# A change to a kernel

A Trainium2 kernel in raw Bass. Each change is traced through the code before it is run; then its result is given, and at the end why.

## The inputs

From the reference program:

~~~python
D_MODEL = 2048
BATCH = 1
SEQ = 256
DEPTH = 1
HEAD_DIM = 128
N_ATTN_HEADS = 8
ATTN_WIDTH = N_ATTN_HEADS * HEAD_DIM
CONV_WIDTH = D_MODEL - ATTN_WIDTH
CONV_GROUPS = CONV_WIDTH // HEAD_DIM
CONV_KSIZE = 3
IN_PROJ_WIDTH = 3 * ATTN_WIDTH + 3 * CONV_WIDTH
MOBA_BLOCK = 256
MOBA_TOPK = 3
QUERY_CHUNK = 32
ROPE_THETA = 10000.0
N_MEM = 256
N_XATTN_HEADS = 4
XATTN_HEAD_DIM = 128
XATTN_WIDTH = N_XATTN_HEADS * XATTN_HEAD_DIM
D_FF = -(-(8 * D_MODEL) // (3 * 256)) * 256
EPS = 1e-6
kernel_name = "hymba_moba_shortconv_hybrid_layer"
_drawn_inputs = setup_inputs
def setup_inputs(seed: int = 0) -> dict:
    key = jax.random.key(seed)
    ks = jax.random.split(key, 24)
    f32 = jnp.float32
    def nrm(k, shape, fan_in):
        return jax.random.normal(k, shape, f32) * (fan_in ** -0.5)
    def gain(k, shape):
        return 1.0 + 0.02 * jax.random.normal(k, shape, f32)
    x = jax.random.normal(ks[0], (BATCH, SEQ, D_MODEL), f32)
    mem = jax.random.normal(ks[1], (BATCH, N_MEM, D_MODEL), f32)
    offset = jax.random.randint(ks[2], (BATCH, 1), 0, SEQ, dtype=jnp.int32)
    positions = (offset + jnp.arange(SEQ, dtype=jnp.int32)[None, :]).astype(jnp.int32)
    return {
        "x": x,
        "mem": mem,
        "positions": positions,
        "g_mix": gain(ks[3], (DEPTH, D_MODEL)),
        "w_in": nrm(ks[4], (DEPTH, D_MODEL, IN_PROJ_WIDTH), D_MODEL),
        "w_conv": nrm(ks[5], (DEPTH, CONV_KSIZE, CONV_WIDTH), CONV_KSIZE),
        "b_conv": 0.02 * jax.random.normal(ks[6], (DEPTH, CONV_WIDTH), f32),
        "g_attn_out": gain(ks[7], (DEPTH, ATTN_WIDTH)),
        "g_conv_out": gain(ks[8], (DEPTH, CONV_WIDTH)),
        "w_out": nrm(ks[9], (DEPTH, D_MODEL, D_MODEL), D_MODEL),
        "g_xattn": gain(ks[10], (DEPTH, D_MODEL)),
        "g_mem": gain(ks[11], (DEPTH, D_MODEL)),
        "w_xq": nrm(ks[12], (DEPTH, D_MODEL, XATTN_WIDTH), D_MODEL),
        "w_xkv": nrm(ks[13], (DEPTH, D_MODEL, 2 * XATTN_WIDTH), D_MODEL),
        "w_xo": nrm(ks[14], (DEPTH, XATTN_WIDTH, D_MODEL), XATTN_WIDTH),
        "g_ffn": gain(ks[15], (DEPTH, D_MODEL)),
        "w_gate": nrm(ks[16], (DEPTH, D_MODEL, D_FF), D_MODEL),
        "w_up": nrm(ks[17], (DEPTH, D_MODEL, D_FF), D_MODEL),
        "w_down": nrm(ks[18], (DEPTH, D_FF, D_MODEL), D_FF),
        "g_final": gain(ks[19], (D_MODEL,)),
    }
def setup_inputs(seed=0):
    import zlib
    import numpy as np
    out = dict(_drawn_inputs(seed))
    spreads = {}
    factors = {'b_conv': 4.653,
     'g_attn_out': 5.348,
     'g_conv_out': 5.672,
     'g_xattn': 8.0,
     'g_mem': 8.0,
     'g_ffn': 4.932,
     'g_final': 2.91}
    for name, (base, spread) in spreads.items():
        noise = np.random.default_rng([zlib.crc32(name.encode()), seed]).standard_normal(out[name].shape)
        drawn = base * np.exp(spread * noise) if base else spread * noise
        out[name] = __import__('jax').numpy.asarray(drawn.astype(out[name].dtype))
    for name, factor in factors.items():
        out[name] = (out[name] * factor).astype(out[name].dtype)
    return out
~~~

## The kernel

This version passes the check below. Parts that the changes do not touch are left out, as marked.

~~~python
from contextlib import ExitStack
import numpy as np
import concourse.bass as bass
from concourse import mybir
D = 2048
SEQ = 256
P = 128
TT = SEQ // P
NH = 8
HD = 128
AW = NH * HD
CW = D - AW
CB = CW // HD
NXH = 4
XW = NXH * HD
FF = -(-(8 * D) // (3 * 256)) * 256
EPS = 1e-6
SCALE = HD ** -0.5
GC = 512
KS = 2
KD = D // P
SPG = KD // KS
RING = 4
LEAD = 2
G_V = 0
G_QK = G_V + AW // GC
G_C = G_QK + 2 * AW // GC
G_X = G_C + 2 * CW // GC
G_KX = G_X + CW // GC
G_OUT = G_KX + XW // GC
G_XQ = G_OUT + D // GC
G_VX = G_XQ + XW // GC
G_XO = G_VX + XW // GC
G_FF = G_XO + D // GC
NFC = FF // GC
G_DN = G_FF + 2 * NFC
J_XO = G_XO * SPG
SXO = XW // (KS * P)
J_FF = J_XO + SXO * (D // GC)
J_DN = J_FF + 2 * NFC * SPG
SDN = FF // (KS * P)
STEPS = J_DN + SDN * (D // GC)
QUADS = 3
QUAD_PARTS = 4
QUAD_AT = (3, 9, 14)
CHUNK_RAW = 2 * SPG
CHUNK = CHUNK_RAW + QUADS * (QUAD_PARTS - 2)
GATE_STEPS = {0: 3, 1: 4, 2: 5, 7: 6, 8: 7}
UP_STEPS = {13: 3, 18: 4, 19: 5, 20: 6, 21: 7}
RAW_DONE = (1, 2, 3, None, 6, 8, 9, None, 12, 14, None, 17, 19, 20, 21, 22)
SUMMED = {3: 3, 7: 6, 10: 9}
V_DN = J_FF + NFC * CHUNK
EXTRA = V_DN - J_DN
VSTEPS = STEPS + EXTRA
UNITS_AT, P1_AT, COMBINED, SILU_AT = 2, 17, 18, 21
PAIR = 2
C_MIX, C_XATTN, C_MEM, C_FFN = 0, KD, 2 * KD, 3 * KD
C_ATTN = 4 * KD
C_CONV = C_ATTN + NH
C_WC = C_CONV + CB
C_BC = C_WC + 3 * CB
NPAR = C_BC + CB
U_H2, U_H3, U_FF = 0, SPG, 2 * SPG
CONV_START = {(G_X + 1) * SPG + 4 + 2 * b: b for b in range(CB)}
CONV_BANKS = (6, 7, 4, 5)
X_LOAD, X_SQUARES, FIRST_OUT = 3, (9, 11), 13
MEM_LOAD, MEM_SQUARES = 13, (20, 22)
ANGLES, TABLES = (11, 12, 13, 14, 15), 18
LINE = 512
ACT_PIECES, DVE_PIECES = ((0, 384), (384, 768)), ((768, 1408), (1408, 2048))
MASKED = -3.0e38
ROUND = 1.5 * 2.0 ** 23
SPLIT = 2.0 ** 11
WARM = 13
PAIRED = 3
V_STEPS = ([(g, s) for s in range(PAIRED) for g in range(2)] +
           [(g, s) for g in range(2) for s in range(PAIRED, SPG)])
X_AT = {V_STEPS.index((0, s)): s for s in range(1, SPG)}
V0_END = V_STEPS.index((0, SPG - 1)) + 1
def two_pi_parts():
    parts, rest = [], 2.0 * np.pi
    for _ in range(4):
        unit = 2.0 ** (np.floor(np.log2(abs(rest))) - 11)
        parts.append(float(np.round(rest / unit) * unit))
        rest -= parts[-1]
    return parts
def build(nc, stream, x, xT, mem, memT, params, pos, inv_freq, g_final, out):
    f32, f32r, i32 = mybir.dt.float32, mybir.dt.float32r, mybir.dt.int32
    ALU, ACT, AX = mybir.AluOpType, mybir.ActivationFunctionType, mybir.AxisListType
    ds = bass.ds
    ctx = ExitStack()
    with ctx:
        top = nc.sbuf_base if isinstance(nc.sbuf_base, int) else nc.sbuf_base()
        place = [-(-top // 64) * 64]
        def sb(name, shape, dt=f32, at=None):
            size = 4 * int(np.prod(shape[1:]))
            spot = place if at is None else at
            line = LINE if size >= LINE else 64
            where = -(-spot[0] // line) * line
            spot[0] = where + -(-size // 64) * 64
            return nc.alloc_sbuf_tensor_at(name, shape, dt, offset=where)
        def next_line():
            place[0] = -(-place[0] // LINE) * LINE
            return place[0]
        def sem(name):
            return ctx.enter_context(nc.semaphore(name))
# ... lines 107 to 111 left out
        ahi = sb("ahi", [P, KD, SEQ], f32r)
        gfin = sb("gfin", [P, D], at=[next_line()])
        alo = sb("alo", [P, KD, SEQ], f32r)
# ... lines 115 to 189 left out
        sfh = sb("sfh", [P, 3, QUADS, P], f32r, at=fat)
        sfl = sb("sfl", [P, 3, QUADS, P], f32r, at=fat)
        form_at = [fat[0] - 2 * 3 * QUADS * P * 4 - 4 * 3 * TT * GC]
        araw = sb("araw", [P, QUADS, KS, TT, P], at=form_at)
        asum = sb("asum", [P, QUAD_PARTS, QUADS, P], at=form_at)
        assert form_at[0] <= fat[0] - 2 * 3 * QUADS * P * 4
        assert fat[0] <= nc.sbuf_usable_end, (fat[0], nc.sbuf_usable_end)
        ps = ctx.enter_context(nc.psum_tensor("ps", [P, 8, GC], f32))
# ... lines 198 to 214 left out
        unit_T, unit_hi, unit_lo = sem("unit_T"), sem("unit_hi"), sem("unit_lo")
# ... lines 216 to 229 left out
        conv_spread = sem("conv_spread")
        conv_norm, conv_hi, merged_conv = sem("conv_norm"), sem("conv_hi"), sem("merged_conv")
        pad_ready = sem("pad_ready")
        q2_T, q2T_ready = sem("q2_T"), [sem("q2T_by_act"), sem("q2T_by_dve")]
        xs_ready, xmax, xneg, xexp = sem("xs_ready"), sem("xmax"), sem("xneg"), sem("xexp")
        xrec, xnorm, xp_T = sem("xrec"), sem("xnorm"), sem("xp_T")
        xpT_ready = [sem("xpT_by_act"), sem("xpT_by_dve")]
        xo_ready, xo_hi, xo_lo = sem("xo_ready"), sem("xo_hi"), sem("xo_lo")
        part_ready, fsum_ready, fvar_ready, frstd_ready = (
            sem(n) for n in ("part_ready", "fsum_ready", "fvar_ready", "frstd_ready"))
        added = sem("added")
        s_sums, s_made, s_hi, s_lo = (sem(n) for n in ("s_sums", "s_made", "s_hi", "s_lo"))
        w_sums, combined, silu_ready, up_sums = (sem(n) for n in ("w_sums", "combined", "silu_ready", "up_sums"))
        p1_copied = sem("p1_copied")
        gained = [sem("gained0"), sem("gained1")]
        final_ready, stored = [sem("final_by_act"), sem("final_by_dve")], sem("stored")
        early_sum, last_squares = sem("early_sum"), sem("last_squares")
        block = ctx.enter_context(nc.Block())
        def conv_blocks(j, later):
            return [CONV_START[j - later]] if j - later in CONV_START else []
        def tile_pair(buf, j):
            return buf[:, j % RING, :]
        def loaded_by(j, it):
            return 16 * (j // RING + 1) + it * (16 // RING)
        def await_out(eng, g, gi=0):
            eng.wait_ge(evacuated[g % 2], gi + (g // 2 + 1))
        def gain(col):
            return par[:, ds(col, 1)]
        def unit_bank(u):
            return 6 if u % 2 == 0 else 7 if u < U_FF - 1 else 1
        def chunk_place(c, p):
            c, p = c + p // CHUNK, p % CHUNK
            v = J_FF + c * CHUNK + p
            for n, at in enumerate(QUAD_AT):
                if at <= p < at + QUAD_PARTS:
                    return v, J_FF + c * CHUNK_RAW + at - 2 * n, QUADS * c + n, p - at
            before = sum(p >= at + QUAD_PARTS for at in QUAD_AT)
            return v, J_FF + c * CHUNK_RAW + p - 2 * before, None, None
        @block.sync
        def _(sp):
# ... lines 270 to 286 left out
            with sp.Fori(0, NFC) as ci:
                for n in range(CHUNK_RAW):
                    done = RAW_DONE[n - RING]
                    if done is None:
                        sp.wait_ge(w_sums, ci * (3 * QUADS) + SUMMED[n - RING])
                    else:
                        sp.wait_ge(lo_ready, ci * CHUNK + (J_FF + done - (CHUNK if n < RING else 0)))
# ... lines 294 to 316 left out
            def root(n):
                pool.wait_ge(var_ready, n + 1)
                nc.gpsimd.tensor_tensor(rstd[:, n, :], vpe[:, n, :], mhalf[:], ALU.pow).then_inc(rstd_ready, 1)
            def rope(h, parity):
                src = proj[:, :, ds(AW + h * (2 * HD), 2 * HD)].rearrange("p t (q f) -> p t q f", q=2)
                lo_half, hi_half = src[:, :, :, 0:HD // 2], src[:, :, :, HD // 2:HD]
                pool.wait_ge(rope_done, 2 * h)
                for n, (a, b) in enumerate(((lo_half, cos), (hi_half, sin), (hi_half, cos), (lo_half, sin))):
                    nc.gpsimd.tensor_tensor(rtmp[:, n], a, b[:], ALU.mult).then_inc(rope_products, 1)
                pool.wait_ge(rope_products, 4 * h + 4)
                dst = qkr[:, parity]
                nc.gpsimd.tensor_tensor(dst[:, :, :, 0:HD // 2], rtmp[:, 0], rtmp[:, 1], ALU.subtract).then_inc(rope_done, 1)
                nc.gpsimd.tensor_tensor(dst[:, :, :, HD // 2:HD], rtmp[:, 2], rtmp[:, 3], ALU.add).then_inc(rope_done, 1)
            def head_root(h):
                pool.wait_ge(o_var, h + 1)
                nc.gpsimd.tensor_tensor(orstd, ovar, mhalf[:], ALU.pow).then_inc(o_rstd, 1)
# ... lines 333 to 361 left out
        def _(pe):
            def tile_product(j, n, k, hi, lo, t, parity, start, stop):
                bank = ps[:, 2 * parity + t, :]
                w_h, w_l = (tile_pair(b, j)[:, n * GC:(n + 1) * GC] for b in (whi, wlo))
                a_h, a_l = (b[:, k, t * P:(t + 1) * P] for b in (hi, lo))
                nc.tensor.matmul(bank, lhsT=a_h, rhs=w_h, start=start, stop=False)
                nc.tensor.matmul(bank, lhsT=a_h, rhs=w_l, start=False, stop=False)
                return nc.tensor.matmul(bank, lhsT=a_l, rhs=w_h, start=False, stop=stop)
            def step(j, it, k, hi, lo, parity, first, last, token_tiles=range(TT)):
                pe.wait_ge(lo_ready, it + (j + 1))
                for t in token_tiles:
                    for n in range(KS):
                        opens = first[t] if isinstance(first, tuple) else first
                        done = tile_product(j, n, k + n, hi, lo, t, parity, opens and n == 0, last and n == KS - 1)
                    if last and t == 0:
                        done.then_inc(tile0_done, 1)
                if TT - 1 in token_tiles:
                    done.then_inc(step_used, 1)
            def bank_free(g, gi=0):
                if g >= 2:
                    pe.wait_ge(evacuated[g % 2], gi + (g // 2))
            def group_step(g, s, hi, lo, it=0, gi=0, n_steps=SPG, j0=None):
                j = (g * SPG if j0 is None else j0) + s
                if s == 0:
                    bank_free(g, gi)
                step(j, it, KS * s, hi, lo, g % 2, s == 0, s == n_steps - 1)
            def unit(u, src, k):
                bank = ps[:, unit_bank(u), :].rearrange("p (k t) -> p k t", k=KS)
                for n in range(KS):
                    for t in range(TT):
                        done = nc.tensor.transpose(bank[:, n, t * P:(t + 1) * P],
                                                   src[:, t, (k + n) * P:(k + n + 1) * P], ident[:])
                done.then_inc(unit_T, 1)
# ... lines 395 to 457 left out
            def conv_front(b):
                await_out(pe, G_X + b // 4)
                bank = CONV_BANKS[b % 4]
                if b == 3:
                    pe.wait_ge(merged_attn, NH)
                if b >= 4:
                    pe.wait_ge(conv_norm, b - 3)
                for n, c in enumerate(((G_X - G_V) * GC, (G_X - G_V) * GC - CW)):
                    for t in range(TT):
                        done = nc.tensor.transpose(ps[:, bank, (n * TT + t) * P:(n * TT + t + 1) * P],
                                                   proj[:, t, c + b * P:c + (b + 1) * P], ident[:])
                done.then_inc(conv_T, 1)
            def conv_sums(b):
                pe.wait_ge(conv_sq, b + 1)
                for t in range(TT):
                    done = nc.tensor.matmul(ps[:, CONV_BANKS[b % 4], SEQ + t:SEQ + t + 1],
                                            lhsT=csq[:, b % 4, t * P:(t + 1) * P], rhs=ones[:, 0:1], start=True, stop=True)
                done.then_inc(conv_ss, 1)
            def conv_spreading(b):
                pe.wait_ge(conv_root, b + 1)
                for t in range(TT):
                    done = nc.tensor.transpose(ps[:, CONV_BANKS[b % 4], t * P:(t + 1) * P],
                                               crstd[:, b, t:t + 1].to_broadcast([P, P]), ident[:])
                done.then_inc(conv_spread, 1)
            def conv_beside(j):
                for b in conv_blocks(j, 4):
                    conv_spreading(b)
                for b in conv_blocks(j, 2):
                    conv_sums(b)
                for b in conv_blocks(j, 0):
                    conv_front(b)
# ... lines 489 to 559 left out
                    if m == 0:
                        pe.wait_ge(xpT_ready[h % 2], h // 2 + 1)
                    done = nc.tensor.matmul(ps[:, 4 + h, 0:SEQ], lhsT=vx[:, m, h * HD:(h + 1) * HD], rhs=xpT[:, h, m, :],
                                            start=m == 0, stop=m == TT - 1)
                    if m == TT - 1:
                        done.then_inc(xo_ready, 1)
            for g in range(G_XO, G_FF):
                for s in range(SXO):
                    if g > G_XO and s == 1:
                        await_out(pe, g - 1)
                        for u in (2 * (g - G_XO - 1), 2 * (g - G_XO - 1) + 1):
                            pe.wait_ge(unit_lo, U_H3 + u - 1)
                            unit(U_H3 + u, res, KS * u)
                    if g == G_XO:
                        pe.wait_ge(xo_lo, KS * (s + 1))
                    group_step(g, s, oxhi, oxlo, n_steps=SXO, j0=J_XO + SXO * (g - G_XO))
            gate_banks = [2 * (G_FF % 2) + t for t in range(TT)]
            up_banks = [2 * ((G_FF + 1) % 2) + t for t in range(TT)]
            def product(bank, a, w, start, stop):
                nc.tensor.matmul(ps[:, bank, :], lhsT=a[0], rhs=w[0], start=start, stop=False)
                nc.tensor.matmul(ps[:, bank, :], lhsT=a[0], rhs=w[1], start=False, stop=False)
                return nc.tensor.matmul(ps[:, bank, :], lhsT=a[1], rhs=w[0], start=False, stop=stop)
            def quad_part(c, ci, n, part):
                v = J_FF + c * CHUNK + QUAD_AT[n] + part
                opens, closes = n == 0, n == QUADS - 1
                left, right = ([b[:, v % RING, half * GC:(half + 1) * GC] for b in (whi, wlo)] for half in range(2))
                def a_block(t, k):
                    return [b[:, KS * n + k, t * P:(t + 1) * P] for b in (ahi, alo)]
                def s_form(f):
                    if f == 0:
                        return [b[:, KS * n, P:2 * P] for b in (ahi, alo)]
                    return [b[:, f - 1, n, :] for b in (sfh, sfl)]
# ... lines 592 to 608 left out
            def quad(c, ci, n):
                if n == 0:
                    bank_free(G_FF + 2 * c + 1, ci)
                    if c == 0:
                        pe.wait_ge(s_lo, 1)
                        pe.wait_ge(unit_lo, U_FF - 2)
                for part in range(QUAD_PARTS):
                    quad_part(c, ci, n, part)
            def chunk(c, ci=0):
                for p in range(CHUNK):
                    if c == 0 and p == 1:
                        await_out(pe, G_FF - 1)
                        for u in (SPG - 2, SPG - 1):
                            pe.wait_ge(unit_lo, U_H3 + u - 1)
                            unit(U_H3 + u, res, KS * u)
                    if c > 0 and p == UNITS_AT:
# ... lines 625 to 627 left out
                    if p in GATE_STEPS:
# ... lines 629 to 631 left out
                        if c == 0:
                            pe.wait_ge(unit_lo, U_H3 + s + 1)
                        step(v, ci * CHUNK, KS * s, ahi, alo, G_FF % 2, p == 0, False)
                    if p in QUAD_AT:
# ... lines 636 to 641 left out
            def ffn_unit(n, ci):
                await_out(pe, G_FF + 1 + 2 * (n // 2), ci)
                pe.wait_ge(unit_lo, ci * 2 + (U_FF + n - 1))
                unit(U_FF + n, fact, KS * (n % 2))
# ... lines 646 to 650 left out
                def down_step(s, token_tiles=range(TT)):
                    step(V_DN + g * SDN + s, 0, KS * s, fhi, flo, (G_DN + g) % 2, s == 0, s == SDN - 1, token_tiles)
# ... lines 653 to 664 left out
        def _(act):
# ... lines 666 to 669 left out
            def cast(j, it=0):
                if isinstance(it, int) and it + j >= VSTEPS:
                    return
                r = j - EXTRA if j >= V_DN else j
                act.wait_ge(w_loaded[r % RING], loaded_by(r, it))
                if j >= RING:
                    act.wait_ge(step_used, it + (j - RING + 1))
                nc.scalar.activation(tile_pair(whi, j), tile_pair(raw, r), ACT.Copy).then_inc(hi_ready, 1)
            def unit(u, k, col, hi, ui=0, uk=0):
                act.wait_ge(unit_T, ui + (u + 1))
                bank = ps[:, unit_bank(u), :].rearrange("p (k t) -> p k t", k=KS)
                if col is None:
                    done = nc.scalar.activation(hi[:, ds(uk + k, KS), :], bank, ACT.Copy)
                else:
                    if U_H3 <= u < U_H3 + QUADS:
                        for n in range(KS):
                            nc.scalar.activation(araw[:, u - U_H3, n], bank[:, n, :].rearrange("p (t m) -> p t m", t=TT),
                                                 ACT.Copy, scale=gain(col + k + n))
                    for n in range(KS):
                        done = nc.scalar.activation(hi[:, k + n, :], bank[:, n, :], ACT.Copy, scale=gain(col + k + n))
                done.then_inc(unit_hi, 1)
            def token_squares(n, t, src, junk):
                if n or t:
                    act.wait_ge(squares, TT * n + t)
                nc.scalar.activation(junk, src[:, t, :], ACT.Square, accum_out=ssq[:, n, t:t + 1]).then_inc(squares, 1)
            def sum_squares(n, src, junk):
                for t in range(TT):
                    token_squares(n, t, src, junk)
            def evacuate(g, end, dst, scale, gi=0, steps=0, func=ACT.Copy):
                act.wait_ge(tile0_done, gi * 2 + (g + 1))
                for t in range(TT):
                    if t:
                        act.wait_ge(step_used, steps + end)
                    done = nc.scalar.activation(dst(t), ps[:, 2 * (g % 2) + t, :], func, scale=scale(t))
                done.then_inc(evacuated[g % 2], 1)
            def untransposed(k, src, col, hi, signal):
                for n in range(KS):
                    done = nc.scalar.activation(hi[:, k + n, :], src[:, n, :], ACT.Copy, scale=gain(col + k + n))
                done.then_inc(signal, 1)
            def mem_tiles(s):
                return mT[s // 4][:, KS * (s % 4):KS * (s % 4 + 1), :]
            def project(g, i=0):
                evacuate(g, SPG * (g + 1) if g > G_V else V0_END, lambda t: proj[:, t, ds(i * (2 * GC) + (g - G_V) * GC, GC)],
                         lambda t: rstd[:, 0, t:t + 1], gi=i, steps=i * (2 * SPG))
            side_banks = ps[:, 4:8, :].rearrange("p b n -> p (b n)")
            act.wait_ge(par_loaded, 16)
            act.wait_ge(first_x_loaded, 16)
            nc.scalar.activation(bhi[:, 0, :], stage[:, 0, :], ACT.Copy, scale=gain(C_MIX)).then_inc(first_x_hi, 1)
            act.wait_ge(second_w_loaded, 16)
            nc.scalar.activation(whi[:, 1, 0:GC], raw[:, 1, 0:GC], ACT.Copy).then_inc(second_hi, 1)
            act.wait_ge(xT_loaded[0], 16)
            nc.scalar.activation(bhi[:, 1, :], stage[:, 1, :], ACT.Copy, scale=gain(C_MIX + 1)).then_inc(x_hi, 1)
            act.wait_ge(w_loaded[0], 16)
            nc.scalar.activation(whi[:, 0, GC:KS * GC], raw[:, 0, GC:KS * GC], ACT.Copy).then_inc(hi_ready, 1)
            act.wait_ge(w_loaded[1], 16)
            nc.scalar.activation(whi[:, 1, GC:KS * GC], raw[:, 1, GC:KS * GC], ACT.Copy).then_inc(hi_ready, 1)
            act.dma_start(posi[:], pos).then_inc(pos_loaded, 16)
            act.dma_start(invf[:], inv_freq).then_inc(pos_loaded, 16)
            for j in range((G_QK + 1) * SPG + 3):
                g, s = divmod(j, SPG)
                if j + LEAD in X_AT:
                    k = KS * X_AT[j + LEAD]
                    act.wait_ge(xT_loaded[X_AT[j + LEAD]], 16)
                    untransposed(k, stage[:, k:k + KS, :], C_MIX, bhi, x_hi)
                cast(j + LEAD)
# ... lines 735 to 761 left out
            def head(h, r):
                if r == 0:
                    act.wait_ge(qk_T, h + 1)
                    act.wait_ge(scores_ready, h + 0)
                    nc.scalar.activation(qkT[:].rearrange("p a b -> p (a b)"), ps[:, 4, :], ACT.Copy).then_inc(qkT_ready, 1)
                if r == 3:
                    act.wait_ge(negmax_ready, h + 1)
# ... lines 769 to 784 left out
            def head_pair(i):
                for n in range(2):
                    for r in range(SPG):
                        j = (G_QK + 1 + n) * SPG + 3 + r
                        cast(j + LEAD, i * (2 * SPG))
                        if r == 5 and not (isinstance(i, int) and G_QK + 1 + n + 2 * i == G_X):
                            project(G_QK + 1 + n, i)
                        head(i * 2 + n, r)
# ... lines 793 to 795 left out
            def conv_in(b):
                act.wait_ge(conv_T, b + 1)
                if b == 0:
                    act.wait_ge(pad_ready, 1)
                if b >= 2:
                    act.wait_ge(conv_tap, 2 * (b - 1))
                if b >= 4:
                    act.wait_ge(merged_conv, b - 3)
                u = ps[:, CONV_BANKS[b % 4], 0:SEQ]
                nc.scalar.activation(uT[:, b % 2, 2:2 + SEQ], u, ACT.Copy)
                nc.scalar.activation(cy[:, b % 4, :], u, ACT.Identity, bias=gain(C_BC + b),
                                     scale=gain(C_WC + 2 * CB + b)).then_inc(conv_u, 1)
            def conv_square(b):
                act.wait_ge(conv_y, b + 1)
                if b >= 4:
                    act.wait_ge(conv_ss, b - 3)
                nc.scalar.activation(csq[:, b % 4, :], cy[:, b % 4, :], ACT.Square).then_inc(conv_sq, 1)
            def conv_out(b):
                act.wait_ge(conv_norm, b + 1)
                nc.scalar.activation(ahi[:, NH + b, :], cy[:, b % 4, :], ACT.Copy).then_inc(conv_hi, 1)
            act.wait_ge(pv_ready, NH)
            for h in range(2):
                act.dma_start(mT[h], memT[:, h * KD // 2:(h + 1) * KD // 2, :]).then_inc(memT_loaded, 16)
            for j in range((G_X + 1) * SPG + 3, J_XO):
# ... lines 820 to 853 left out
                if g == G_VX and s == 1:
                    act.wait_ge(q2_T, 1)
                    nc.scalar.activation(q2T[:, 0:2, :].rearrange("p a b -> p (a b)"), ps[:, 6, :],
                                         ACT.Copy).then_inc(q2T_ready[0], 1)
                if g == G_VX and s in (2, 3):
                    for h in (2 * s - 4, 2 * s - 3):
# ... lines 860 to 864 left out
                if g == G_VX and s == 6:
                    for h in range(0, NXH, 2):
                        act.wait_ge(xp_T, h + 1)
                        nc.scalar.activation(xpT[:, h].rearrange("p a b -> p (a b)"), ps[:, 4 + h, :],
                                             ACT.Copy).then_inc(xpT_ready[0], 1)
            cast(J_XO + LEAD)
            act.wait_ge(tile0_done, G_VX + 1)
            nc.scalar.activation(vx[:, 0, :], ps[:, 2 * (G_VX % 2), :], ACT.Copy,
                                 scale=rstd[:, 1, 0:1]).then_inc(evacuated[G_VX % 2], 1)
            for h in range(NXH):
                act.wait_ge(xo_ready, h + 1)
                nc.scalar.activation(oxhi[:, h, :], ps[:, 4 + h, 0:SEQ], ACT.Copy).then_inc(xo_hi, 1)
            for j in range(J_XO + 1, J_FF):
                cast(j + LEAD)
                if (j - J_XO) % SXO == 1 and j - J_XO > SXO:
                    for n in range(2):
                        u = 2 * ((j - J_XO) // SXO - 1) + n
                        unit(U_H3 + u, KS * u, C_FFN, ahi)
            def chunk_cast(c, p, ci=0):
                v, j, q, part = chunk_place(c, p)
                whi_here, src = whi[:, v % RING, :], tile_pair(raw, j)
                raw_it = ci * CHUNK_RAW
                if part is None or part == 0:
                    act.wait_ge(w_loaded[j % RING], loaded_by(j, raw_it))
                if part == 0:
                    act.wait_ge(w_loaded[(j + 1) % RING], loaded_by(j + 1, raw_it))
                if part in (2, 3):
                    act.wait_ge(w_sums, ci * (3 * QUADS) + (3 * q + part))
                if part in (0, 2):
                    src = tile_pair(raw, j + 1)
                if part == 3:
                    src = wsum[:]
                if part == 0:
                    whi_here, src = whi_here[:, GC:KS * GC], src[:, GC:KS * GC]
                act.wait_ge(step_used, ci * CHUNK + (v - RING + 1))
                nc.scalar.activation(whi_here, src, ACT.Copy).then_inc(hi_ready, 1)
            def p1_copy(c, ci=0):
                act.wait_ge(step_used, ci * CHUNK + (J_FF + c * CHUNK + QUAD_AT[-1] + 2))
                nc.scalar.activation(fact[:, 0, :], ps[:, 4, :], ACT.Copy).then_inc(p1_copied, 1)
            def gate(c, ci=0):
                await_out(act, G_FF + 2 * c, ci)
                if c == 0:
                    act.wait_ge(rstd_ready, 4)
                for t in range(TT):
                    done = nc.scalar.activation(silu[:, t, :], silu[:, t, :], ACT.Silu, scale=rstd[:, 3, t:t + 1])
                done.then_inc(silu_ready, 1)
            for p in range(CHUNK):
                chunk_cast(0, p + LEAD)
                if p == 1:
                    act.wait_ge(s_made, 1)
                    nc.scalar.activation(ahi[:, 0:KS * QUADS:KS, P:2 * P], asum[:, 0], ACT.Copy)
                    nc.scalar.activation(sfh[:].rearrange("p f n m -> p (f n m)"),
                                         asum[:, 1:QUAD_PARTS].rearrange("p f n m -> p (f n m)"), ACT.Copy).then_inc(s_hi, 1)
                if p == 2:
                    for u in (SPG - 2, SPG - 1):
                        unit(U_H3 + u, KS * u, C_FFN, ahi)
                if p == 6:
                    await_out(act, G_FF - 1)
                    token_squares(3, 0, res, junk1[:])
                if p == 8:
                    token_squares(3, 1, res, junk1[:])
                if p == P1_AT:
                    p1_copy(0)
                if p == SILU_AT:
                    gate(0)
            def gated_chunk(c, ci):
                for p in range(CHUNK):
                    chunk_cast(c, p + LEAD, ci)
                    if p == P1_AT:
                        p1_copy(c, ci)
                    if p == SILU_AT:
                        gate(c, ci)
                    if p == UNITS_AT + 1:
                        for n in range(2 * (c - 1), 2 * c):
                            unit(U_FF + n, KS * n, None, fhi, ui=ci * 2, uk=ci * (2 * KS))
# ... lines 940 to 942 left out
            def result_squares(g, t):
                if t == 0:
                    act.wait_ge(added, g + 1)
                else:
                    await_out(act, G_DN + g)
                if g or t:
                    act.wait_ge(part_ready, TT * g + t)
                nc.scalar.activation(junk2[:], res[:, t, g * GC:(g + 1) * GC], ACT.Square,
                                     accum_out=part[:, t, g:g + 1]).then_inc(part_ready, 1)
# ... lines 952 to 971 left out
            for t in range(TT):
# ... lines 973 to 983 left out
                for n, (a, b) in enumerate(ACT_PIECES):
                    nc.scalar.activation(yout[:, t, a:b], yout[:, t, a:b], ACT.Copy,
                                         scale=frstd[:, t:t + 1]).then_inc(final_ready[0], 1)
                    if n == 0:
                        continue
# ... lines 989 to 992 left out
        def _(dve):
            vec = nc.vector
            def split(j, it=0):
                if isinstance(it, int) and j >= VSTEPS:
                    return
                r = j - EXTRA if j >= V_DN else j
                dve.wait_ge(hi_ready, it + (j + 1))
                vec.tensor_tensor(tile_pair(wlo, j), tile_pair(raw, r), tile_pair(whi, j).bitcast(f32),
                                  ALU.subtract).then_inc(lo_ready, 1)
            def unit(u, k, col, hi, lo, ui=0, uk=0):
                dve.wait_ge(unit_hi, ui + (u + 1))
                bank = ps[:, unit_bank(u), :].rearrange("p (k t) -> p k t", k=KS)
                if col is None:
                    here = ds(uk + k, KS)
                    done = vec.tensor_tensor(lo[:, here, :], bank, hi[:, here, :].bitcast(f32), ALU.subtract)
                else:
                    for n in range(KS):
                        done = vec.scalar_tensor_tensor(lo[:, k + n, :], bank[:, n, :], gain(col + k + n),
                                                        hi[:, k + n, :].bitcast(f32), ALU.mult, ALU.subtract)
                done.then_inc(unit_lo, 1)
            def variance(n):
                dve.wait_ge(squares, TT * (n + 1))
                vec.tensor_scalar(vpe[:, n, :], ssq[:, n, :], 1.0 / D, EPS, ALU.mult, ALU.add).then_inc(var_ready, 1)
            def add_group(g, end):
                first = G_DN if g >= G_DN else G_XO if g >= G_XO else G_OUT
                dve.wait_ge(tile0_done, g + 1)
                for t in range(TT):
                    if t:
                        dve.wait_ge(step_used, end)
                    cols = res[:, t, (g - first) * GC:(g - first + 1) * GC]
                    done = vec.tensor_tensor(cols, ps[:, 2 * (g % 2) + t, :], cols, ALU.add)
                done.then_inc(evacuated[g % 2], 1)
            def untransposed(k, src, col, hi, lo, hi_signal, count, signal):
                dve.wait_ge(hi_signal, count)
                for n in range(KS):
                    done = vec.scalar_tensor_tensor(lo[:, k + n, :], src[:, n, :], gain(col + k + n),
                                                    hi[:, k + n, :].bitcast(f32), ALU.mult, ALU.subtract)
                done.then_inc(signal, 1)
            def mem_tiles(s):
                return mT[s // 4][:, KS * (s % 4):KS * (s % 4 + 1), :]
            chained = [0]
            def angles(piece):
                def chain(done):
                    chained[0] += 1
                    done.then_inc(table_step, 1)
                    dve.wait_ge(table_step, chained[0])
# ... lines 1039 to 1058 left out
                def turn(a, over, by):
                    chain(vec.tensor_scalar(w, a, over, by, ALU.is_gt if over > 0 else ALU.is_lt, ALU.mult))
                    chain(vec.tensor_tensor(a, a, w, ALU.add))
# ... lines 1062 to 1138 left out
            def gated_input(n):
                g = G_X + n
                dve.wait_ge(rstd_ready, 1)
                await_out(dve, G_C + n)
                dve.wait_ge(tile0_done, g + 1)
                c0, x0 = (G_C - G_V + n) * GC, (g - G_V) * GC
                for t in range(TT):
                    if t:
                        dve.wait_ge(step_used, SPG * (g + 1))
                    done = vec.scalar_tensor_tensor(proj[:, t, x0:x0 + GC], ps[:, 2 * (g % 2) + t, :], rstd[:, 0, t:t + 1],
                                                    proj[:, t, c0:c0 + GC], ALU.mult, ALU.mult)
                done.then_inc(evacuated[g % 2], 1)
            def head_pair(i):
                for n in range(2):
                    for r in range(SPG):
                        split((G_QK + 1 + n) * SPG + 3 + r + LEAD, i * (2 * SPG))
                        if r == 5 and isinstance(i, int) and G_QK + 1 + n + 2 * i == G_X:
                            gated_input(0)
                        head(i * 2 + n, r)
# ... lines 1158 to 1161 left out
            def conv_taps(b):
                y = cy[:, b % 4, :]
                dve.wait_ge(conv_u, b + 1)
                vec.scalar_tensor_tensor(y, uT[:, b % 2, 1:1 + SEQ], gain(C_WC + CB + b), y,
                                         ALU.mult, ALU.add).then_inc(conv_tap, 1)
                dve.wait_ge(conv_tap, 2 * b + 1)
                vec.scalar_tensor_tensor(y, uT[:, b % 2, 0:SEQ], gain(C_WC + b), y, ALU.mult, ALU.add).then_inc(conv_tap, 1)
                dve.wait_ge(conv_tap, 2 * b + 2)
                vec.tensor_tensor(y, ps[:, CONV_BANKS[b % 4], SEQ:2 * SEQ], y, ALU.mult).then_inc(conv_y, 1)
            def conv_mean(b):
                dve.wait_ge(conv_ss, b + 1)
                vec.tensor_scalar(cvar[:, b, :], ps[:, CONV_BANKS[b % 4], SEQ:SEQ + TT], 1.0 / HD, EPS,
                                  ALU.mult, ALU.add).then_inc(conv_var, 1)
            def conv_scale(b):
                y = cy[:, b % 4, :]
                dve.wait_ge(conv_spread, b + 1)
                vec.scalar_tensor_tensor(y, y, gain(C_CONV + b), ps[:, CONV_BANKS[b % 4], 0:SEQ],
                                         ALU.mult, ALU.mult).then_inc(conv_norm, 1)
            dve.wait_ge(scores_ready, NH)
            vec.memset(uT[:, :, 0:2], 0.0).then_inc(pad_ready, 1)
            def x_max(h):
                dve.wait_ge(xs_ready, h + 1)
                vec.reduce_max(xmx[:, h, :], ps[:, 4 + h, :].rearrange("p (t m) -> p t m", t=TT), AX.X).then_inc(xmax, 1)
                dve.wait_ge(xmax, h + 1)
                vec.tensor_scalar(xnegm[:, h, :], xmx[:, h, :], -SCALE, None, ALU.mult).then_inc(xneg, 1)
            def x_normalise(h):
                dve.wait_ge(xexp, TT * (h + 1))
                vec.reciprocal(xrd[:, h, :], xden[:, h, :]).then_inc(xrec, 1)
                dve.wait_ge(xrec, h + 1)
                for t in range(TT):
                    vec.tensor_scalar(xp[:, h, t, :], xp[:, h, t, :], xrd[:, h, t:t + 1], None, ALU.mult).then_inc(xnorm, 1)
# ... lines 1193 to 1229 left out
                if g == G_VX and s == 6:
                    for h in range(1, NXH, 2):
                        dve.wait_ge(xp_T, h + 1)
                        vec.tensor_copy(xpT[:, h].rearrange("p a b -> p (a b)"), ps[:, 4 + h, :]).then_inc(xpT_ready[1], 1)
            split(J_XO + LEAD)
            dve.wait_ge(step_used, J_XO)
            vec.tensor_scalar(vx[:, 1, :], ps[:, 2 * (G_VX % 2) + 1, :], rstd[:, 1, 1:2], None, ALU.mult).then_inc(vx_by_dve, 1)
            for h in range(NXH):
                dve.wait_ge(xo_hi, h + 1)
                vec.tensor_tensor(oxlo[:, h, :], ps[:, 4 + h, 0:SEQ], oxhi[:, h, :].bitcast(f32),
                                  ALU.subtract).then_inc(xo_lo, 1)
            dve.wait_ge(squares, 3 * TT)
            for j in range(J_XO + 1, J_FF):
                split(j + LEAD)
                n = j - J_XO
                if n % SXO == 0:
                    add_group(G_XO + n // SXO - 1, j)
                if n % SXO == 1 and n > SXO:
                    for m in range(2):
                        u = 2 * (n // SXO - 1) + m
                        unit(U_H3 + u, KS * u, C_FFN, ahi, alo)
            def up(c, ci=0):
                dve.wait_ge(silu_ready, ci + (c + 1))
                dve.wait_ge(combined, ci * 4 + (4 * c + 4))
                dve.wait_ge(tile0_done, ci * 2 + (G_FF + 2 * c + 2))
                for t in range(TT):
                    if t:
                        dve.wait_ge(step_used, ci * CHUNK + (J_FF + (c + 1) * CHUNK))
                    vec.tensor_tensor(fact[:, t, :], ps[:, 2 * ((G_FF + 1) % 2) + t, :], fact[:, t, :],
                                      ALU.add).then_inc(up_sums, 1)
                    dve.wait_ge(up_sums, ci * TT + (TT * c + t + 1))
                    done = vec.scalar_tensor_tensor(fact[:, t, :], fact[:, t, :], rstd[:, 3, t:t + 1],
                                                    silu[:, t, :], ALU.mult, ALU.mult)
                done.then_inc(evacuated[(G_FF + 1) % 2], 1)
            def combine(c, ci=0):
# ... lines 1265 to 1268 left out
                dve.wait_ge(p1_copied, ci + (c + 1))
                dve.wait_ge(step_used, ci * CHUNK + (J_FF + c * CHUNK + QUAD_AT[-1] + QUAD_PARTS))
                vec.tensor_tensor(silu[:, 0, :], ps[:, gate_bank, :], uu[:, 0, :], ALU.add)
                vec.tensor_tensor(uu[:, 0, :], p6, uu[:, 0, :], ALU.add).then_inc(combined, 1)
                dve.wait_ge(combined, ci * 4 + (base + 1))
                vec.tensor_tensor(uu[:, 1, :], p7, uu[:, 0, :], ALU.add).then_inc(combined, 1)
                vec.tensor_tensor(uu[:, 0, :], p5, uu[:, 0, :], ALU.add).then_inc(combined, 1)
                dve.wait_ge(combined, ci * 4 + (base + 2))
                vec.tensor_tensor(silu[:, 1, :], ps[:, gate_bank + 1, :], uu[:, 1, :],
                                  ALU.add).then_inc(evacuated[G_FF % 2], 1)
                vec.tensor_tensor(uu[:, 1, :], p5, uu[:, 1, :], ALU.add).then_inc(combined, 1)
            def chunk_split(c, p, ci=0):
                v, j, q, part = chunk_place(c, p)
                hi_here, lo_here, src = whi[:, v % RING, :], wlo[:, v % RING, :], tile_pair(raw, j)
                if part == 0:
                    hi_here, lo_here = hi_here[:, GC:KS * GC], lo_here[:, GC:KS * GC]
                if part is not None:
                    b11_b21, b12_b22 = tile_pair(raw, j), tile_pair(raw, j + 1)
                    b11, b12, b22 = b11_b21[:, 0:GC], b12_b22[:, 0:GC], b12_b22[:, GC:KS * GC]
                    sums = ci * (3 * QUADS)
                dve.wait_ge(hi_ready, ci * CHUNK + (v + 1))
                if part == 0:
                    vec.tensor_tensor(b12, b12, b11, ALU.subtract).then_inc(w_sums, 1)
                    src = b22
                if part == 2:
                    src = b12_b22
                if part == 3:
                    src = wsum[:]
                vec.tensor_tensor(lo_here, src, hi_here.bitcast(f32), ALU.subtract).then_inc(lo_ready, 1)
                if part == 0:
                    dve.wait_ge(w_sums, sums + (3 * q + 1))
                    vec.tensor_tensor(b22, b22, b12, ALU.subtract).then_inc(w_sums, 1)
                if part == 1:
                    dve.wait_ge(w_sums, sums + (3 * q + 2))
                    if q == 0:
                        dve.wait_ge(s_lo, 1)
                    both = b11_b21.rearrange("p (h n) -> p h n", h=2)
                    vec.tensor_tensor(wsum[:].rearrange("p (h n) -> p h n", h=2), both,
                                      b22.unsqueeze(1).to_broadcast([P, 2, GC]), ALU.subtract).then_inc(w_sums, 1)
            def s_forms():
                a11, a21, a12, a22 = (araw[:, :, k, t, :] for k in range(KS) for t in range(TT))
                forms = asum
                vec.tensor_tensor(forms[:, 0], a21, a22, ALU.add).then_inc(s_sums, 1)
                vec.tensor_tensor(forms[:, 2], a21, a11, ALU.subtract)
                dve.wait_ge(s_sums, 1)
                vec.tensor_tensor(forms[:, 1], forms[:, 0], a11, ALU.subtract).then_inc(s_sums, 1)
                dve.wait_ge(s_sums, 2)
                vec.tensor_tensor(forms[:, 3], a12, forms[:, 1], ALU.subtract).then_inc(s_made, 1)
            for p in range(CHUNK):
                chunk_split(0, p + LEAD)
                if p == 0:
                    add_group(G_FF - 1, J_FF)
                    s_forms()
                if p == 1:
                    dve.wait_ge(s_hi, 1)
                    vec.tensor_tensor(alo[:, 0:KS * QUADS:KS, P:2 * P], asum[:, 0],
                                      ahi[:, 0:KS * QUADS:KS, P:2 * P].bitcast(f32), ALU.subtract)
                    vec.tensor_tensor(sfl[:].rearrange("p f n m -> p (f n m)"),
                                      asum[:, 1:QUAD_PARTS].rearrange("p f n m -> p (f n m)"),
                                      sfh[:].rearrange("p f n m -> p (f n m)").bitcast(f32), ALU.subtract).then_inc(s_lo, 1)
                if p == 3:
                    for u in (SPG - 2, SPG - 1):
                        unit(U_H3 + u, KS * u, C_FFN, ahi, alo)
                if p == 15:
                    variance(3)
                if p == COMBINED:
                    combine(0)
            def gated_chunk(c, ci):
                for p in range(CHUNK):
                    chunk_split(c, p + LEAD, ci)
                    if p == 0:
                        up(c - 1, ci)
                    if p == COMBINED:
                        combine(c, ci)
                    if p == UNITS_AT + 1:
                        for n in range(2 * (c - 1), 2 * c):
                            unit(U_FF + n, KS * n, None, fhi, flo, ui=ci * 2, uk=ci * (2 * KS))
# ... lines 1346 to 1382 left out
            dve.wait_ge(fsum_ready, TT)
            vec.tensor_scalar(fpre, fss, 1.0 / D, EPS, ALU.mult, ALU.add).then_inc(early_sum, 1)
            for t in range(TT):
                finish_group(D // GC - 1, t)
                dve.wait_ge(early_sum, 1)
                dve.wait_ge(last_squares, t + 1)
                vec.scalar_tensor_tensor(fvar[:, t:t + 1], part[:, t, D // GC - 1:D // GC], 1.0 / D, fpre[:, t:t + 1],
                                         ALU.mult, ALU.add).then_inc(fvar_ready, 1)
                dve.wait_ge(frstd_ready, t + 1)
                dve.wait_ge(gained[t], D // GC)
# ... lines 1393 to 1395 left out
def tiles(w):
    k, n = w.shape
    return w.reshape(k // (KS * P), KS, P, n // GC, GC).transpose(3, 0, 2, 1, 4).reshape(-1, P, KS * GC)
def kernel(**inputs):
# ... lines 1400 to 1419 left out
    arrays = {
# ... lines 1421 to 1427 left out
        "inv_freq": np.tile(freq, (P, 1)),
# ... lines 1429 to 1431 left out
    args = [nc.dram_tensor(n, v.shape, mybir.dt.from_np(v.dtype), kind="ExternalInput").ap() for n, v in arrays.items()]
    out = nc.dram_tensor("y_out", (SEQ, D), mybir.dt.float32, kind="ExternalOutput").ap()
# ... lines 1434 to 1437 left out
~~~

## The check

Each version is built for the chip and then run in the instruction-level simulator with its race detector on. The run must end, and the outputs must be finite and agree with the reference within bounds. A version can fail by a data race, a semaphore race, a deadlock, NaN or inf, wrong values, a read of memory that it has not written, or a refusal by the build. The simulator fills memory that was never written with NaN and refuses most reads of bytes that still belong to an earlier tile.

## Change 1, to the kernel above

~~~diff
--- before.py
+++ after.py
@@ -239,6 +239,7 @@
             sem(n) for n in ("part_ready", "fsum_ready", "fvar_ready", "frstd_ready"))
         added = sem("added")
         s_sums, s_made, s_hi, s_lo = (sem(n) for n in ("s_sums", "s_made", "s_hi", "s_lo"))
+        araw_made = sem("araw_made")
         w_sums, combined, silu_ready, up_sums = (sem(n) for n in ("w_sums", "combined", "silu_ready", "up_sums"))
         p1_copied = sem("p1_copied")
         gained = [sem("gained0"), sem("gained1")]
@@ -569,6 +570,8 @@
                         await_out(pe, g - 1)
                         for u in (2 * (g - G_XO - 1), 2 * (g - G_XO - 1) + 1):
                             pe.wait_ge(unit_lo, U_H3 + u - 1)
+                            if 2 <= u < QUADS + 2:
+                                pe.wait_ge(araw_made, u - 1)
                             unit(U_H3 + u, res, KS * u)
                     if g == G_XO:
                         pe.wait_ge(xo_lo, KS * (s + 1))
@@ -681,13 +684,15 @@
                 if col is None:
                     done = nc.scalar.activation(hi[:, ds(uk + k, KS), :], bank, ACT.Copy)
                 else:
-                    if U_H3 <= u < U_H3 + QUADS:
-                        for n in range(KS):
-                            nc.scalar.activation(araw[:, u - U_H3, n], bank[:, n, :].rearrange("p (t m) -> p t m", t=TT),
-                                                 ACT.Copy, scale=gain(col + k + n))
                     for n in range(KS):
                         done = nc.scalar.activation(hi[:, k + n, :], bank[:, n, :], ACT.Copy, scale=gain(col + k + n))
                 done.then_inc(unit_hi, 1)
+            def raw_copy(u):
+                bank = ps[:, unit_bank(U_H3 + u), :].rearrange("p (k t) -> p k t", k=KS)
+                for n in range(KS):
+                    done = nc.scalar.activation(araw[:, u, n], bank[:, n, :].rearrange("p (t m) -> p t m", t=TT),
+                                                ACT.Copy, scale=gain(C_FFN + KS * u + n))
+                done.then_inc(araw_made, 1)
             def token_squares(n, t, src, junk):
                 if n or t:
                     act.wait_ge(squares, TT * n + t)
@@ -877,9 +882,15 @@
             for j in range(J_XO + 1, J_FF):
                 cast(j + LEAD)
                 if (j - J_XO) % SXO == 1 and j - J_XO > SXO:
-                    for n in range(2):
-                        u = 2 * ((j - J_XO) // SXO - 1) + n
+                    first_unit = 2 * ((j - J_XO) // SXO - 1)
+                    for u in (first_unit, first_unit + 1):
                         unit(U_H3 + u, KS * u, C_FFN, ahi)
+                    for u in range(first_unit, min(first_unit + 2, QUADS)):
+                        raw_copy(u)
+            act.wait_ge(s_made, 1)
+            nc.scalar.activation(ahi[:, 0:KS * QUADS:KS, P:2 * P], asum[:, 0], ACT.Copy)
+            nc.scalar.activation(sfh[:].rearrange("p f n m -> p (f n m)"),
+                                 asum[:, 1:QUAD_PARTS].rearrange("p f n m -> p (f n m)"), ACT.Copy).then_inc(s_hi, 1)
             def chunk_cast(c, p, ci=0):
                 v, j, q, part = chunk_place(c, p)
                 whi_here, src = whi[:, v % RING, :], tile_pair(raw, j)
@@ -910,11 +921,6 @@
                 done.then_inc(silu_ready, 1)
             for p in range(CHUNK):
                 chunk_cast(0, p + LEAD)
-                if p == 1:
-                    act.wait_ge(s_made, 1)
-                    nc.scalar.activation(ahi[:, 0:KS * QUADS:KS, P:2 * P], asum[:, 0], ACT.Copy)
-                    nc.scalar.activation(sfh[:].rearrange("p f n m -> p (f n m)"),
-                                         asum[:, 1:QUAD_PARTS].rearrange("p f n m -> p (f n m)"), ACT.Copy).then_inc(s_hi, 1)
                 if p == 2:
                     for u in (SPG - 2, SPG - 1):
                         unit(U_H3 + u, KS * u, C_FFN, ahi)
@@ -1239,11 +1245,30 @@
                 vec.tensor_tensor(oxlo[:, h, :], ps[:, 4 + h, 0:SEQ], oxhi[:, h, :].bitcast(f32),
                                   ALU.subtract).then_inc(xo_lo, 1)
             dve.wait_ge(squares, 3 * TT)
+            def s_forms():
+                dve.wait_ge(araw_made, QUADS)
+                a11, a21, a12, a22 = (araw[:, :, k, t, :] for k in range(KS) for t in range(TT))
+                forms = asum
+                vec.tensor_tensor(forms[:, 0], a21, a22, ALU.add).then_inc(s_sums, 1)
+                vec.tensor_tensor(forms[:, 2], a21, a11, ALU.subtract)
+                dve.wait_ge(s_sums, 1)
+                vec.tensor_tensor(forms[:, 1], forms[:, 0], a11, ALU.subtract).then_inc(s_sums, 1)
+                dve.wait_ge(s_sums, 2)
+                vec.tensor_tensor(forms[:, 3], a12, forms[:, 1], ALU.subtract).then_inc(s_made, 1)
+            def s_lows():
+                dve.wait_ge(s_hi, 1)
+                vec.tensor_tensor(alo[:, 0:KS * QUADS:KS, P:2 * P], asum[:, 0],
+                                  ahi[:, 0:KS * QUADS:KS, P:2 * P].bitcast(f32), ALU.subtract)
+                vec.tensor_tensor(sfl[:].rearrange("p f n m -> p (f n m)"),
+                                  asum[:, 1:QUAD_PARTS].rearrange("p f n m -> p (f n m)"),
+                                  sfh[:].rearrange("p f n m -> p (f n m)").bitcast(f32), ALU.subtract).then_inc(s_lo, 1)
             for j in range(J_XO + 1, J_FF):
-                split(j + LEAD)
                 n = j - J_XO
                 if n % SXO == 0:
                     add_group(G_XO + n // SXO - 1, j)
+                split(j + LEAD)
+                if n == 3 * SXO:
+                    s_forms()
                 if n % SXO == 1 and n > SXO:
                     for m in range(2):
                         u = 2 * (n // SXO - 1) + m
@@ -1305,27 +1330,11 @@
                     both = b11_b21.rearrange("p (h n) -> p h n", h=2)
                     vec.tensor_tensor(wsum[:].rearrange("p (h n) -> p h n", h=2), both,
                                       b22.unsqueeze(1).to_broadcast([P, 2, GC]), ALU.subtract).then_inc(w_sums, 1)
-            def s_forms():
-                a11, a21, a12, a22 = (araw[:, :, k, t, :] for k in range(KS) for t in range(TT))
-                forms = asum
-                vec.tensor_tensor(forms[:, 0], a21, a22, ALU.add).then_inc(s_sums, 1)
-                vec.tensor_tensor(forms[:, 2], a21, a11, ALU.subtract)
-                dve.wait_ge(s_sums, 1)
-                vec.tensor_tensor(forms[:, 1], forms[:, 0], a11, ALU.subtract).then_inc(s_sums, 1)
-                dve.wait_ge(s_sums, 2)
-                vec.tensor_tensor(forms[:, 3], a12, forms[:, 1], ALU.subtract).then_inc(s_made, 1)
             for p in range(CHUNK):
                 chunk_split(0, p + LEAD)
                 if p == 0:
                     add_group(G_FF - 1, J_FF)
-                    s_forms()
-                if p == 1:
-                    dve.wait_ge(s_hi, 1)
-                    vec.tensor_tensor(alo[:, 0:KS * QUADS:KS, P:2 * P], asum[:, 0],
-                                      ahi[:, 0:KS * QUADS:KS, P:2 * P].bitcast(f32), ALU.subtract)
-                    vec.tensor_tensor(sfl[:].rearrange("p f n m -> p (f n m)"),
-                                      asum[:, 1:QUAD_PARTS].rearrange("p f n m -> p (f n m)"),
-                                      sfh[:].rearrange("p f n m -> p (f n m)").bitcast(f32), ALU.subtract).then_inc(s_lo, 1)
+                    s_lows()
                 if p == 3:
                     for u in (SPG - 2, SPG - 1):
                         unit(U_H3 + u, KS * u, C_FFN, ahi, alo)
~~~

### Trace

1. The hunks, in order.
- A new semaphore `araw_made`.
- PE, groups G_XO+1 to G_XO+3: `pe.wait_ge(araw_made, u - 1)` for 2 <= u < 5, before the transposes into bank 6 or 7.
- ACT `unit`: the `araw` copies are removed. A new `raw_copy(u)` reads bank 6 or 7, writes `araw[:, u]` and increments `araw_made`.
- ACT XO loop: both units run first, then `raw_copy`. After the loop come the `s_made` wait, the S writes into `ahi` and `sfh`, and `s_hi`.
- ACT chunk loop: the block at p == 1 is removed.
- DVE XO loop: `s_forms` and `s_lows` are defined there. `add_group` precedes `split`. `s_forms()` runs at n == 6 (SXO = 2).
- DVE chunk loop: `s_forms` moves out, and `s_lows` runs at p == 0 instead of p == 1.

2. Trips. J_FF - J_XO = 2 * 4 = 8, so n runs from 1 to 7. Units run at n = 3 (u = 0, 1), n = 5 (2, 3) and n = 7 (4, 5). ACT calls `raw_copy` for range(0, 2), then range(2, 3), then range(4, 3), which is empty. `araw_made` therefore ends at 3 = QUADS, which is exactly what `dve.wait_ge(araw_made, QUADS)` asks.

3. Does PE overwrite a bank before its raw copy? With U_H3 = 8, even u uses bank 6 and odd u uses bank 7. Unit 2 overwrites unit 0's bank and waits for `araw_made` 1; unit 3 waits for 2; unit 4 waits for 3. Unit 5 overwrites unit 3's bank, which has no raw copy. `unit_lo >= U_H3 + u - 1` covers the DVE reader. This closes at the new PE wait.

4. Is there a cycle at n = 6? `s_forms` needs `raw_copy(2)`, which ACT issues at n = 5 after `unit_T` for units 2 and 3. PE gives those in group G_XO+2 at s = 1, after `await_out` of G_XO+1, which DVE evacuates at n = 4. The raw copies that PE awaits there were issued at ACT n = 3. At n = 6 DVE runs `add_group(G_XO + 2, j)` before `s_forms`, so PE units 4 and 5 can proceed. No cycle.

5. Does moving `split` behind `add_group` starve PE? `add_group` at j waits for `step_used >= j`, so PE needs `lo_ready` up to j. The preceding splits reached index (j-1)+2 = j+1, a count of j+2. ACT's `cast(j+2)` needs only `step_used` j-1. This closes with a margin of two.

6. ACT's post-loop `s_made` wait: all it needs is DVE through n = 6, and ACT at n = 7 has already cast J_FF+1. DVE at p = 0 needs `hi_ready` from `chunk_cast(0, 2)`, which follows `s_hi` on ACT and needs `step_used` J_FF-1. PE has both operands of J_FF-2 without it. `s_lows` waits for `s_hi`, already issued. No cycle.

7. Is the early S write over `ahi[:, 0/2/4, 128:256]` safe? DVE reads the old values in `unit` for u = 0, 1, 2 at n = 3 and 5, before `s_forms`. VectorE is strict FIFO, and `s_made` comes from a later DVE instruction. PE's gate steps start at s = 3 (`GATE_STEPS = {0: 3, ...}`), so k >= 6, and the printed `s_form` takes the S data. `alo` is rewritten after `s_hi`, which follows `s_made`. The rest of `quad_part` and `chunk` is left out. No fault is found in the printed lines.

8. Who writes `asum` and `araw` before their reads? `araw` is written by `raw_copy` 0 to 2 and ordered by `araw_made`. `forms[:, 0]` and `forms[:, 1]` are each waited through `s_sums`. `forms[:, 2]` has no increment, but a later DVE increment follows it in a strict FIFO. ACT reads after `s_made`.

9. Overlays: `araw` takes 3*2*2*128*4 = 6144 bytes and `asum` 4*3*128*4 = 6144, together 12288 = 4*3*TT*GC, so they do not overlap each other. Formerly `asum` and `sfh` were written only after `add_group(G_FF - 1, J_FF)`, which saw `step_used` reach J_FF. Now both writes can precede PE's last XO steps, which read `oxhi` and `oxlo`. The lines that place what else lives under `fat` are left out, so an overlap is possible but not shown.

10. Does anything else share banks 6 and 7 with the moved reads? In the old `unit`, both kinds of copy preceded `done.then_inc(unit_hi, 1)`, and DVE's `dve.wait_ge(unit_hi, ui + (u + 1))` kept its bank reads after every ACT read. In the new code `unit` u = 0 increments `unit_hi` to 9. ACT then runs unit 1 and `raw_copy(0)`, which reads bank 6 on all partitions. DVE, free once `unit_hi` is 9, reads bank 6 in `scalar_tensor_tensor(lo[:, k + n, :], bank[:, n, :], ...)`.

11. Does any wait separate those two reads? ACT's `raw_copy` has no wait. DVE's first wait on `araw_made` is at n = 6, after units 0 to 3. At n = 3, DVE may also be busy in `split` of 1024 fp32 elements while ACT runs units 0 and 1 (four 256-element copies). DVE's unit 0 reads then land near `raw_copy(0)`, and the same holds for unit 1 in bank 7 and for unit 2 at n = 5.

12. Is two reads in one bank harmless? As a byte race it would be, since nothing is written. The Trainium skill's PSUM page says otherwise for the bank: two different engines on one bank and quadrant at once raise `PSUM_COLLISION`, ScalarE read with VectorE read included, and colliding readers mostly get wrong data. The suspicion stands: the accesses are unordered on the same bank and the same four quadrants.

13. Operands: `raw_copy` writes fp32 SBUF from a PSUM view with a `[P, 1]` scale, the same shape as the removed instruction. One more semaphore is added. SBUF does not grow.

14. Weighing: the counts, bank reuse by PE, deadlock order and the S-form data all close. What remains is the unordered ACT and DVE reading of banks 6 and 7 from the first unit pair on, first met at n = 3. Behind it stands the possible early write of `asum` or `sfh` over buffers whose placement is left out. Both are of the same kind. The forecast is a PSUM bank conflict, with a pass remaining possible if two reads are not counted as a conflict by the check.

Verdict before the run: it fails with a data race (chance of passing: 45 in 100).

### Result

The version failed with a data race.

~~~text
PsumBankConflict: PSUM bank conflict (core 0): DVE READ(ps) and the earlier Activation READ(ps) both use PSUM bank 6, partitions 0-31, and nothing orders them: the earlier instruction is Activation instruction #376 and engine DVE is only synchronized with Activation instructions through #372.
Prior Instruction I-5282 : ACT Activation out=[dt.float32@araw_114_set+256:[[1536, 128], [1, 256]]] in=[dt.float32@ps_set+3328:[[4096, 128], [1, 256]], 0, dt.float32@par_59_set+49:[[112, 128], [1, 1]], 0] func=ActivationFunctionType.Copy  update:S[araw_made]++1
Current Instruction I-6737 : DVE TensorScalarPtr wait:S[unit_hi]>=9 out=[dt.float32r@alo_56_set:[[4096, 128], [1, 256]]] in=[dt.float32@ps_set+3072:[[4096, 128], [1, 256]], dt.float32@par_59_set+48:[[112, 128], [1, 1]], dt.float32@ahi_54_set:[[4096, 128], [1, 256]]] op0=AluOpType.mult reverse0=False op1=AluOpType.subtract reverse1=False apply_transpose=False is_tensor_scalar_addr=False is_scalar_tensor_tensor=True is_tensor_tensor_scan=False negate_second_output=False 
~~~

## Trying a fix

Steps 10 to 12 found it: instruction #376 is the second read in `raw_copy(0)`, on bank 6, while DVE's unit 8 waits only for `unit_hi` 9, synchronized through #372. DVE must also await `araw_made`; units 9 and 10 have the same gap.

~~~diff
--- before.py
+++ after.py
@@ -1013,4 +1013,6 @@
                     done = vec.tensor_tensor(lo[:, here, :], bank, hi[:, here, :].bitcast(f32), ALU.subtract)
                 else:
+                    if U_H3 <= u < U_H3 + QUADS:
+                        dve.wait_ge(araw_made, u - U_H3 + 1)
                     for n in range(KS):
                         done = vec.scalar_tensor_tensor(lo[:, k + n, :], bank[:, n, :], gain(col + k + n),
~~~

DVE units 8, 9 and 10 now start after `araw_made` 1, 2 and 3, so both raw reads of each bank are finished. No cycle appears: ACT needs the transposes of units 2 and 3, whose `unit_lo` waits are 9 and 10, and neither asks for DVE's unit 10. The remaining risk is step 9: the earlier `asum` and `sfh` writes may overlay buffers placed in left-out lines. A pass is somewhat likelier. Chance of passing: 66 in 100.

The patched version passed the check.

The run confirms the cure: the check passes with DVE's units 8 to 10 held for their raw copies; a chip run was not made. It gives up the overlap of each of those `alo` subtractions with the raw copy of its own bank, which is the overlap that was the fault. The wait for `QUADS` in `s_forms` and the three PE waits on `araw_made` now add no order, since DVE's waits and `unit_lo` 9, 10 and 11 carry it. No other printed place needs mending.

## Why change 1 failed

The deciding rule is that two engines may not read one bank and quadrant at once. The Trainium skill's PSUM page states it for ScalarE and VectorE reads: an error and mostly wrong data. A chip is harmed whenever the reads overlap; how often is not run. Before change 1 the `araw` copies stood ahead of `done.then_inc(unit_hi, 1)`, so DVE's wait covered every ACT read.

The trace in hindsight. Steps 10 to 12 decided it, and the message names that very pair. The doubt left in step 14, whether two reads count for the check, is settled: they do.

Step 9 rested on left-out placement lines. The patched version keeps the early `asum` and `sfh` writes, and the check reported nothing there. Step 7 left part of `quad_part` and `chunk` unseen, and the early S writes also stand in the patched version. The later pairs in step 11 (unit 1 in bank 7, unit 2 at n = 5) have the same gap in the code, though the message stops at the first; the patch orders them too, and no run tested them alone.

To carry over. When a PSUM read on one engine is moved behind the semaphore increment that releases another engine's read of the same bank and quadrant, check for a wait between the two, even though both only read.
